# A change to a kernel

A Trainium2 kernel in Tile. Each change is traced through the code before it is run; then its result is given, and at the end why.

## The inputs

From the reference program:

~~~python
D_MODEL = 1024
BATCH = 1
SEQ = 1024
DEPTH = 1
N_MIXERS = 2
FNET_GROUPS = 8
FNET_GROUP_DIM = D_MODEL // FNET_GROUPS
DIFF_HEADS = 8
DK = D_MODEL // (2 * DIFF_HEADS)
DV = 2 * DK
QK_WIDTH = DIFF_HEADS * 2 * DK
V_WIDTH = DIFF_HEADS * DV
Q_BLOCK = 128
ALIBI_MAX_BIAS = 8.0
D_FF = 2816
CONV_WIDTH = 3
LN_EPS = 1e-5
ALPHA = (2.0 * DEPTH) ** 0.25
BETA = (8.0 * DEPTH) ** -0.25
kernel_name = "hybrid_fnet_diffattn_encoder"
_drawn_inputs = setup_inputs
def setup_inputs(seed: int = 0) -> dict:
    key = jax.random.key(seed)
    keys = iter(jax.random.split(key, 64))
    def nrm(shape, scale):
        return jax.random.normal(next(keys), shape, jnp.float32) * scale
    def gain(n):
        return 1.0 + nrm((n,), 0.02)
    d = {}
    d["x"] = nrm((BATCH, SEQ, D_MODEL), 1.0)
    d["c"] = nrm((BATCH, D_MODEL), 1.0)
    def ada(prefix):
        d[prefix + "ada_w"] = nrm((D_MODEL, 6 * D_MODEL), 0.5 * D_MODEL ** -0.5)
        d[prefix + "ada_b"] = nrm((6 * D_MODEL,), 0.01)
    def ln(name):
        d[name + "_g"] = gain(D_MODEL)
        d[name + "_b"] = nrm((D_MODEL,), 0.01)
    def ffn(prefix):
        d[prefix + "ffn_w_up"] = nrm((D_MODEL, 2 * D_FF), BETA * D_MODEL ** -0.5)
        d[prefix + "ffn_conv_w"] = nrm((CONV_WIDTH, 2 * D_FF), CONV_WIDTH ** -0.5)
        d[prefix + "ffn_conv_b"] = nrm((2 * D_FF,), 0.01)
        d[prefix + "ffn_w_down"] = nrm((D_FF, D_MODEL), BETA * D_FF ** -0.5)
    ada("l0_")
    d["l0_fnet_w_out"] = nrm((D_MODEL, D_MODEL), BETA * D_MODEL ** -0.5)
    ln("l0_ln_mix")
    ffn("l0_")
    ln("l0_ln_ffn")
    ada("l1_")
    w_qk = nrm((D_MODEL, 2 * QK_WIDTH), D_MODEL ** -0.5)
    w_v = nrm((D_MODEL, V_WIDTH), BETA * D_MODEL ** -0.5)
    d["l1_attn_w_in"] = jnp.concatenate([w_qk, w_v], axis=1)
    d["l1_attn_lambda_q1"] = nrm((DK,), 0.1)
    d["l1_attn_lambda_k1"] = nrm((DK,), 0.1)
    d["l1_attn_lambda_q2"] = nrm((DK,), 0.1)
    d["l1_attn_lambda_k2"] = nrm((DK,), 0.1)
    d["l1_attn_subln_g"] = gain(DV)
    d["l1_attn_w_out"] = nrm((V_WIDTH, D_MODEL), BETA * V_WIDTH ** -0.5)
    ln("l1_ln_mix")
    ffn("l1_")
    ln("l1_ln_ffn")
    return d
def setup_inputs(seed=0):
    import zlib
    import numpy as np
    out = dict(_drawn_inputs(seed))
    spreads = {}
    factors = {'l0_ada_b': 8.0,
     'l0_ln_mix_g': 7.338,
     'l0_ln_mix_b': 14.852,
     'l0_ffn_conv_b': 64.0,
     'l0_ln_ffn_g': 8.004,
     'l0_ln_ffn_b': 16.336,
     'l0_ffn_w_up': 3.813,
     'l0_ffn_conv_w': 3.782,
     'l0_ffn_w_down': 3.751}
    for name, (base, spread) in spreads.items():
        noise = np.random.default_rng([zlib.crc32(name.encode()), seed]).standard_normal(out[name].shape)
        drawn = base * np.exp(spread * noise) if base else spread * noise
        out[name] = __import__('jax').numpy.asarray(drawn.astype(out[name].dtype))
    for name, factor in factors.items():
        out[name] = (out[name] * factor).astype(out[name].dtype)
    return out
~~~

## The kernel

This version passes the check below.

~~~python
import math
from contextlib import ExitStack
import concourse.bass as bass
import concourse.tile as tile
from concourse import mybir
from concourse._compat import with_exitstack
F32 = mybir.dt.float32
F32R = mybir.dt.float32r
AF = mybir.ActivationFunctionType
ALU = mybir.AluOpType
MS = bass.MemoryType
S = 1024
D = 1024
F = 2816
NB = F // 128
KT = D // 128
ALPHA = 2.0 ** 0.25
EPS = 1e-5
HALF_DC = 0.5 * S / math.sqrt(S * 128.0)
IN_NAMES = (
    "x", "xm", "c", "ada_w", "ada_b", "ada_b2", "w_ab", "w_ny", "mix_g", "mix_b", "w_up", "cw",
    "w_down", "ffn_g", "ffn_b", "dft_odd", "dft_even", "dft_ch", "ny_ch", "ny_mask", "ident",
)
@with_exitstack
def encoder_layer(ctx: ExitStack, tc: tile.TileContext, I, out: bass.AP):
    nc = tc.nc
    act, dve, pool, pe, sp = nc.scalar, nc.vector, nc.gpsimd, nc.tensor, nc.sync
    cp = ctx.enter_context(tc.tile_pool(name="cp", bufs=1))
    sm = ctx.enter_context(tc.tile_pool(name="sm", bufs=6))
    big = ctx.enter_context(tc.tile_pool(name="big", bufs=1))
    dram = ctx.enter_context(tc.tile_pool(name="dram", bufs=1, space=MS.DRAM))
    def slot(i, shape, dt, name):
        return big.tile([128] + list(shape), dt, tag=f"s{i}", name=name)
    x1d = dram.tile([S, D], F32, name="x1d")
    gd = dram.tile([NB, 128, S], F32, name="gd")
    def split(hi, lo, src):
        act.activation(hi, src, AF.Copy)
        dve.tensor_tensor(lo, src, hi, ALU.subtract)
    mhalf = cp.tile([128, 1], F32, name="mhalf")
    pool.memset(mhalf, -0.5)
    ccol = cp.tile([128, KT], F32, name="ccol")
    sp.dma_start(ccol, I["c"])
    pairs = ((0, 4), (2, 6), (1, 5), (3, 7))
    xt = [None] * 8
    for pr in pairs:
        for t in pr[::-1]:
            xt[t] = slot(t, [D], F32, f"x{t}")
            sp.dma_start(xt[t], I["x"][128 * t : 128 * t + 128, :])
    stage_c1 = []
    for i in range(3):
        r = slot(36 + i, [2, 512], F32, f"c1raw{i}")
        sp.dma_start(r, I["dft_odd"][:, 2 * i : 2 * i + 2, :] if i < 2 else I["dft_even"])
        stage_c1.append(r)
    sel = cp.tile([128, 4, 128], F32, name="sel")
    pool.memset(sel, 0.0)
    for i in range(4):
        pool.memset(sel[32 * i : 32 * i + 1, i, :], 1.0)
    ca = cp.tile([128, KT], F32, name="ca")
    act.activation(ca, ccol, AF.Silu)
    cb = cp.tile([128, KT, 32], F32, name="cb")
    dve.tensor_copy(cb, ca.unsqueeze(2).broadcast_to([128, KT, 32]))
    psA = tc.tile_pool(name="psA", bufs=1, space=MS.PSUM)
    ps = psA.__enter__()
    def bank(i, name, shape=(512,)):
        return ps.tile([128] + list(shape), F32, tag=f"b{i}", name=name)
    mod_r, mod_c = {}, {}
    n_aw = [0]
    def ada_load(sec, part=0, parts=1):
        n = 1024 // parts
        abt = cp.tile([128, 256], F32, tag="abt", bufs=2, name=f"abt{sec}_{part}")
        sp.dma_start(abt[:, : n // 4], I["ada_b"][sec] if parts == 1 else I["ada_b2"][sec, part])
        ws = []
        c0 = 1024 * sec + n * part
        for i in range(KT // parts):
            w = slot(31 + n_aw[0] % 3, [parts, n], F32, f"aw{sec}_{part}_{i}")
            n_aw[0] += 1
            rows = I["ada_w"][128 * parts * i : 128 * parts * (i + 1), c0 : c0 + n]
            sp.dma_start(w, rows.rearrange("(k p) n -> p k n", p=128))
            ws += [w[:, k, :] for k in range(parts)]
        return abt, ws, n // 4, f"{sec}_{part}"
    def ada_mm(sec, loaded, col=None):
        abt, ws, q, nm = loaded
        pm = bank(7, f"ada{nm}", (q,))
        for kt in range(KT):
            for g in range(4):
                pe.matmul(pm[32 * g : 32 * g + 32, :], cb[:, kt, :], ws[kt][:, q * g : q * g + q],
                          start=(kt == 0), stop=(kt == KT - 1), tile_position=(0, 32 * g))
        dve.tensor_tensor(abt[:, :q], pm, abt[:, :q], ALU.add)
        mod_r[sec] = abt
        if col is not None:
            nb_ = q // 128
            pt = bank(7, f"adat{nm}", (nb_, 128))
            for b in range(nb_):
                pe.transpose(pt[:, b, :], abt[:, 128 * b : 128 * b + 128], ident)
            dve.tensor_copy(col.rearrange("p (i b) -> p i b", b=nb_), pt.rearrange("p b (i r) -> p i b r", r=32)[:, :, :, 0])
    def row_bcast(sec, dst, get_bank):
        for h in range(2):
            pb = get_bank(f"bc{sec}_{h}")
            for q in range(2):
                pe.matmul(pb[:, 256 * q : 256 * q + 256], sel[:, 2 * h + q, :], mod_r[sec], start=True, stop=True)
            act.activation(dst[:, 512 * h : 512 * h + 512], pb, AF.Copy)
    SH1, SC1, G1, SH2, SC2, G2 = range(6)
    ident = cp.tile([128, 128], F32, name="ident")
    sp.dma_start(ident, I["ident"])
    sc1 = cp.tile([128, 8], F32, name="sc1")
    sc1r = cp.tile([128, 8], F32, name="sc1r")
    for part in range(2):
        cs = slice(4 * part, 4 * part + 4)
        ada_mm(SC1, ada_load(SC1, part, 2), sc1r[:, cs])
        dve.tensor_scalar(sc1[:, cs], sc1r[:, cs], 1.0, None, ALU.add)
    sh1 = cp.tile([128, 8], F32, name="sh1")
    dch = slot(45, [512], F32, "dch")
    sp.dma_start(dch, I["dft_ch"])
    nyr = slot(44, [8, 128], F32, "nyr")
    sp.dma_start(nyr, I["ny_ch"])
    nym = cp.tile([128, 8], F32, name="nym")
    sp.dma_start(nym, I["ny_mask"])
    ada_mm(SH1, ada_load(SH1), sh1)
    shpm = cp.tile([128, 8, 2], F32, name="shpm")
    for k, sgn in ((0, 1.0), (1, -1.0)):
        dve.tensor_scalar(shpm[:, :, k], sh1, sgn * HALF_DC, None, ALU.mult)
    bh = [slot(8 + 2 * t, [D], F32R, f"bh{t}") for t in range(4)]
    bl = [slot(9 + 2 * t, [D], F32R, f"bl{t}") for t in range(4)]
    eh = [[slot(16 + 4 * t + 2 * q, [D], F32R, f"eh{q}{t}") for t in range(2)] for q in range(2)]
    el = [[slot(17 + 4 * t + 2 * q, [D], F32R, f"el{q}{t}") for t in range(2)] for q in range(2)]
    n_f = [0]
    def fold_split(name, a, b, op, h, l, cs):
        v = slot(39 + n_f[0] % 5, [512], F32, f"f{name}_{cs.start}")
        n_f[0] += 1
        dve.tensor_tensor(v, a[:, cs], b[:, cs], op)
        split(h[:, cs], l[:, cs], v)
    for t, t4 in pairs:
        ve = sm.tile([128, 2], F32, tag="ve2", name=f"vea{t}")
        mu = sm.tile([128, 2], F32, tag="mu2", name=f"mua{t}")
        junk = slot(46, [D], F32, f"junk{t}")
        su = sm.tile([128, 2], F32, tag="su2", name=f"sua{t}")
        act.activation(junk, xt[t4], AF.Copy, accum_out=su[:, 0:1])
        dve.tensor_scalar(mu[:, 1:2], su[:, 0:1], -1.0 / D, None, ALU.mult)
        act.activation(junk, xt[t4], AF.Square, bias=mu[:, 1:2], accum_out=su[:, 1:2])
        dve.tensor_scalar(ve[:, 1:2], su[:, 1:2], 1.0 / D, EPS, ALU.mult, ALU.add)
        st = sm.tile([128, 2, 6], F32, tag="st", name=f"sta{t}")
        for q in range(2):
            dve.bn_stats(st[:, q, :], xt[t][:, 512 * q : 512 * q + 512])
        mv = sm.tile([128, 2], F32, tag="mv", name=f"mva{t}")
        dve.bn_aggr(mv, st)
        dve.tensor_scalar(ve[:, 0:1], mv[:, 1:2], EPS, None, ALU.add)
        dve.tensor_scalar(mu[:, 0:1], mv[:, 0:1], -1.0, None, ALU.mult)
        rs = sm.tile([128, 2], F32, tag="rs2", name=f"rsa{t}")
        pool.tensor_tensor(rs, ve, mhalf.broadcast_to([128, 2]), ALU.pow)
        nb = sm.tile([128, 2], F32, tag="nb2", name=f"nba{t}")
        dve.tensor_tensor(nb, mu, rs, ALU.mult)
        for i, tt in enumerate((t, t4)):
            act.activation(xt[tt], xt[tt], AF.Identity, scale=rs[:, i : i + 1], bias=nb[:, i : i + 1])
    c1h, c1l = [], []
    for i in range(3):
        h = slot(25 + 2 * i, [2, 512], F32R, f"c1h{i}")
        l = slot(26 + 2 * i, [2, 512], F32R, f"c1l{i}")
        split(h, l, stage_c1[i])
        c1h.append(h)
        c1l.append(l)
    for c0 in (0, 512):
        cs = slice(c0, c0 + 512)
        for t, t4 in pairs:
            fold_split(f"b{t}", xt[t], xt[t4], ALU.subtract, bh[t], bl[t], cs)
        for t, t4 in pairs:
            dve.tensor_tensor(xt[t][:, cs], xt[t][:, cs], xt[t4][:, cs], ALU.add)
        for p in (0, 1):
            for q, op in ((0, ALU.add), (1, ALU.subtract)):
                fold_split(f"e{q}{p}", xt[p], xt[p + 2], op, eh[q][p], el[q][p], cs)
    dch_hl = slot(24, [2, 512], F32R, "dch_hl")
    dch_h, dch_l = dch_hl[:, 0], dch_hl[:, 1]
    split(dch_h, dch_l, dch)
    nyt = slot(48, [8, 128], F32R, "nyt")
    act.activation(nyt, nyr, AF.Copy)
    w_raw = {}
    w_slots = ((35, 46), (47, 6), (25, 26), (27, 28))
    e_slots = (45, 34, 30, 46)
    def w_load(gp):
        a = slot(w_slots[gp][0], [D], F32, f"wa{gp}")
        b = slot(w_slots[gp][1], [D], F32, f"wb{gp}")
        sp.dma_start(a, I["w_ab"][0, :, gp, :])
        sp.dma_start(b, I["w_ab"][1, :, gp, :])
        w_raw[gp] = (a, b)
    w_load(0)
    w_load(1)
    ada_mm(G1, ada_load(G1))
    g1 = slot(7, [D], F32, "g1")
    row_bcast(G1, g1, lambda n: bank(7, n))
    P_t, Q_t = [None] * 4, [None] * 4
    zt = slot(29, [2, 4, 128], F32R, "zt")
    pool.memset(zt.bitcast(F32), 0.0)
    zn = cp.tile([128, 128], F32R, name="zn")
    pool.memset(zn.bitcast(F32), 0.0)
    dcs = cp.tile([128, 8, 2], F32, name="dcs")
    u5 = cp.tile([128, 2, 8], F32R, name="u5")
    pN = bank(6, "pN")
    n_o = [0]
    def hl3(ps_ap, hi_l, lo_l, hi_r, lo_r, first, last):
        pe.matmul(ps_ap, hi_l, hi_r, start=first, stop=False)
        pe.matmul(ps_ap, hi_l, lo_r, start=False, stop=False)
        pe.matmul(ps_ap, lo_l, hi_r, start=False, stop=last)
    def obank(name):
        n_o[0] += 1
        return bank(n_o[0] % 4, name)
    def mm_odd(c):
        cs = slice(128 * c, 128 * c + 128)
        po = obank(f"po{c}")
        for i, t in enumerate((0, 2, 1, 3)):
            hl3(po, bh[t][:, cs], bl[t][:, cs], c1h[t // 2][:, t % 2, :], c1l[t // 2][:, t % 2, :], i == 0, i == 3)
        return po
    def mm_even(c):
        cs = slice(128 * c, 128 * c + 128)
        pv = obank(f"pe{c}")
        for q in range(2):
            fs = slice(256 * q, 256 * q + 256)
            for t in range(2):
                hl3(pv[:, fs], eh[q][t][:, cs], el[q][t][:, cs], c1h[2][:, t, fs], c1l[2][:, t, fs], t == 0, t == 1)
        return pv
    def odd(u):
        return u.rearrange("p (h i r) -> p h i r", h=2, r=2)[:, :, :, 1]
    def even(u):
        return u.rearrange("p (h i r) -> p r h i", h=2, r=4)[:, 0:4:2]
    uv = {}
    LOOK = 1
    pos_ = {c: mm_odd(c) for c in range(LOOK)}
    for c in range(8):
        pv = mm_even(c)
        po = pos_.pop(c)
        uh = slot(2 * (c % 3), [1024], F32R, f"uh{c}")
        ul = slot(2 * (c % 3) + 1, [1024], F32R, f"ul{c}")
        po_v = po.rearrange("p (h i) -> p h i", h=2)
        pv_v = pv.rearrange("p (q h i) -> p q h i", q=2, h=2)
        sc = sc1[:, c : c + 1]
        act.activation(odd(uh), po_v, AF.Identity, scale=sc)
        dve.scalar_tensor_tensor(odd(ul), po_v, sc, odd(uh), ALU.mult, ALU.subtract)
        for q in range(2):
            act.activation(even(uh)[:, q], pv_v[:, q], AF.Identity, scale=sc)
            dve.scalar_tensor_tensor(even(ul)[:, q], pv_v[:, q], sc, even(uh)[:, q], ALU.mult, ALU.subtract)
        dve.scalar_tensor_tensor(dcs[:, c, :], pv[:, 0:256:128], sc, shpm[:, c, :], ALU.mult, ALU.add)
        dve.tensor_copy(uh[:, 0:1], dcs[:, c, 0:1])
        dve.tensor_tensor(ul[:, 0:1], dcs[:, c, 0:1], uh[:, 0:1], ALU.subtract)
        uv[c] = (uh, ul)
        if c + LOOK < 8:
            pos_[c + LOOK] = mm_odd(c + LOOK)
        for k, u in enumerate((uh, ul)):
            pe.matmul(pN, nyt[:, c, :], u[:, 0:512], start=(c == 0 and k == 0), stop=(c == 7 and k == 1))
        if c % 2 == 0:
            continue
        gp = c // 2
        pp = bank(4, f"pp{gp}")
        pq = bank(5, f"pq{gp}")
        for dst, base, rng in ((pp, 0, slice(0, 512)), (pq, 256, slice(512, 1024))):
            for e in range(2):
                uh, ul = uv[2 * gp + e]
                ls = slice(base + 128 * e, base + 128 * e + 128)
                hl3(dst, dch_h[:, ls], dch_l[:, ls], uh[:, rng], ul[:, rng], e == 0, e == 1)
        P_t[gp] = slot(36 + gp, [2, 512], F32R, f"P{gp}")
        Q_t[gp] = slot(40 + gp, [2, 512], F32R, f"Q{gp}")
        split(P_t[gp][:, 0, :], P_t[gp][:, 1, :], pp)
        pool.memset(Q_t[gp][:, :, 0:1].bitcast(F32), 0.0)
        split(Q_t[gp][:, 0, 1:512], Q_t[gp][:, 1, 1:512], pq[:, 1:512])
    w_load(2)
    w_load(3)
    alt = cp.tile([128, 128], F32R, name="alt")
    act.activation(alt, nyr[:, 0, 0:1].broadcast_to([128, 128]), AF.Copy)
    W = {}
    for gp in range(4):
        a, b = w_raw[gp]
        e = slot(e_slots[gp], [D], F32, f"we{gp}")
        pool.tensor_tensor(e, a, b, ALU.add)
        pool.tensor_tensor(a, a, b, ALU.subtract)
        for k, w in ((0, e), (1, a)):
            dve.tensor_tensor(w, w, g1, ALU.mult)
            h = slot(8 + 4 * gp + 2 * k, [D], F32R, f"wh{gp}_{k}")
            l = slot(9 + 4 * gp + 2 * k, [D], F32R, f"wl{gp}_{k}")
            split(h, l, w)
            W[gp, k] = (h, l)
    split(u5[:, 0, :], u5[:, 1, :], dcs[:, :, 1])
    p5 = bank(4, "p5", (4,))
    for e in range(2):
        ls = slice(128 * e, 128 * e + 128)
        hl3(p5, dch_h[:, ls], dch_l[:, ls], u5[:, 0, e::2], u5[:, 1, e::2], e == 0, e == 1)
    split(zt[:, 0, :, 0], zt[:, 1, :, 0], p5)
    p8 = bank(5, "p8", (8,))
    for k in range(2):
        pe.matmul(p8, alt, u5[:, k, :], start=(k == 0), stop=(k == 1))
    n5 = cp.tile([128, 1], F32, name="n5")
    n5j = cp.tile([128, 8], F32, name="n5j")
    dve.scalar_tensor_tensor(n5j, p8, 1.0, nym, ALU.mult, ALU.mult, accum_out=n5)
    nyk = slot(44, [512], F32R, "nyk")
    for dst, src in ((nyk, pN), (zn[:, 0:1], n5)):
        act.activation(dst, src, AF.Copy)
        dve.tensor_tensor(dst[64:72], src[64:72], dst[64:72], ALU.subtract)
    wr = slot(6, [D], F32, "wnr")
    sp.dma_start(wr, I["w_ny"])
    dve.tensor_tensor(wr, wr, g1, ALU.mult)
    wn = slot(24, [D], F32R, "wn")
    act.activation(wn, wr, AF.Copy)
    dve.tensor_tensor(wn[32:40], wr[32:40], wn[32:40], ALU.subtract)
    sh2 = cp.tile([128, 8], F32, name="sh2")
    ada_mm(SH2, ada_load(SH2), sh2)
    sc2 = cp.tile([128, 8], F32, name="sc2")
    sc2r = cp.tile([128, 8], F32, name="sc2r")
    ada_mm(SC2, ada_load(SC2), sc2r)
    dve.tensor_scalar(sc2, sc2r, 1.0, None, ALU.add)
    mixg = slot(47, [D], F32, "mixg")
    sp.dma_start(mixg, I["mix_g"])
    mixb = slot(46, [D], F32, "mixb")
    sp.dma_start(mixb, I["mix_b"])
    h2t = [slot(k, [S], F32, f"h2t{k}") for k in range(KT)]
    l_g2 = None
    def inv_std(ss, name):
        ve = sm.tile([128, 1], F32, tag="ve", name=f"ve_{name}")
        dve.tensor_scalar(ve, ss, 1.0 / D, EPS, ALU.mult, ALU.add)
        rs = sm.tile([128, 1], F32, tag="rs", name=f"rs_{name}")
        pool.tensor_tensor(rs, ve, mhalf, ALU.pow)
        return rs
    for t in range(4):
        ts_ = slice(128 * t, 128 * t + 128)
        xr = []
        for m, src in ((0, I["x"]), (1, I["xm"])):
            v = slot(25 + (2 * t + m) % 3, [D], F32, f"xr{t}_{m}")
            sp.dma_start(v, src[ts_, :])
            xr.append(v)
        if t == 2:
            l_g2 = ada_load(G2)
        s_ = [slot(28 + (2 * t + m) % 3, [D], F32, f"s{t}_{m}") for m in range(2)]
        sums = [sm.tile([128, 2], F32, tag=f"sum{m}", name=f"sum{t}_{m}") for m in range(2)]
        for h in range(2):
            hs = slice(512 * h, 512 * h + 512)
            pa = bank((4 * t + 2 * h) % 6, f"A{t}_{h}")
            pb = bank((4 * t + 2 * h + 1) % 6, f"B{t}_{h}")
            for gp in range(4):
                hl3(pa, P_t[gp][:, 0, ts_], P_t[gp][:, 1, ts_], W[gp, 0][0][:, hs], W[gp, 0][1][:, hs], gp == 0, False)
            pe.matmul(pa, nyk[:, ts_], wn[:, hs], start=False, stop=True)
            for gp in range(4):
                hl3(pb, Q_t[gp][:, 0, ts_], Q_t[gp][:, 1, ts_], W[gp, 1][0][:, hs], W[gp, 1][1][:, hs],
                    gp == 0, gp == 3 and t > 0)
            if t == 0:
                for gp in range(4):
                    hl3(pb, zt[:, 0, gp, :], zt[:, 1, gp, :], W[gp, 0][0][:, hs], W[gp, 0][1][:, hs], False, False)
                pe.matmul(pb, zn, wn[:, hs], start=False, stop=True)
            for m in range(2):
                dve.scalar_tensor_tensor(xr[m][:, hs], xr[m][:, hs], ALPHA, pa, ALU.mult, ALU.add)
                dve.scalar_tensor_tensor(s_[m][:, hs], pb, (-1.0, 1.0)[m], xr[m][:, hs], ALU.mult, ALU.add,
                                         accum_out=sums[m][:, h : h + 1])
        for m in range(2):
            nm = f"m{t}_{m}"
            x1 = s_[m]
            nmu = sm.tile([128, 1], F32, tag="nmu", name=f"nmu{nm}")
            dve.tensor_scalar(nmu, sums[m][:, 0:1], sums[m][:, 1:2], -1.0 / D, ALU.add, ALU.mult)
            ss = sm.tile([128, 1], F32, tag="ss", name=f"ss{nm}")
            act.activation(xr[m], x1, AF.Square, bias=nmu, accum_out=ss)
            rs = inv_std(ss, nm)
            dve.scalar_tensor_tensor(x1, x1, nmu, mixg, ALU.add, ALU.mult)
            sx = sm.tile([128, 1], F32, tag="sx", name=f"sx{nm}")
            dve.scalar_tensor_tensor(x1, x1, rs, mixb, ALU.mult, ALU.add, accum_out=sx)
            pool.dma_start(x1d[512 * m + 128 * t : 512 * m + 128 * t + 128, :], x1)
            nmu2 = sm.tile([128, 1], F32, tag="nmu2", name=f"nmv{nm}")
            dve.tensor_scalar(nmu2, sx, -1.0 / D, None, ALU.mult)
            hh = slot((35, 48)[m], [D], F32, f"h{nm}")
            ss2 = sm.tile([128, 1], F32, tag="ss2", name=f"st{nm}")
            act.activation(hh, x1, AF.Square, bias=nmu2, accum_out=ss2)
            rs2 = inv_std(ss2, "h" + nm)
            nb = sm.tile([128, 1], F32, tag="nb", name=f"nb{nm}")
            dve.tensor_tensor(nb, nmu2, rs2, ALU.mult)
            dve.tensor_scalar(hh, x1, rs2, nb, ALU.mult, ALU.add)
            for q in range(2):
                pt = bank(6 + q, f"tr{nm}_{q}", (4, 128))
                for b in range(4):
                    k = 4 * q + b
                    pe.transpose(pt[:, b, :], hh[:, 128 * k : 128 * k + 128], ident)
                for b in range(4):
                    k = 4 * q + b
                    if m == 0:
                        parts = [(h2t[k][:, ts_], pt[:, b, :])]
                    elif t == 0:
                        parts = [(h2t[k][:, 512:513], pt[:, b, 0:1]), (h2t[k][:, 897:1024][:, ::-1], pt[:, b, 1:128])]
                    else:
                        parts = [(h2t[k][:, 897 - 128 * t : 1025 - 128 * t][:, ::-1], pt[:, b, :])]
                    for dst, src in parts:
                        if b == 3:
                            act.activation(dst, src, AF.Identity, scale=sc2[:, k : k + 1], bias=sh2[:, k : k + 1])
                        else:
                            dve.tensor_scalar(dst, src, sc2[:, k : k + 1], sh2[:, k : k + 1], ALU.mult, ALU.add)
    T_slots = list(range(8, 24)) + list(range(36, 44)) + [24, 44, 25, 26]
    B = {(kh, ph): [h2t[4 * kh + q][:, 512 * ph : 512 * ph + 512] for q in range(4)] for kh in range(2) for ph in range(2)}
    ops = {}
    def t_op(name, n, pieces):
        hi, lo = [], []
        for i in range(2):
            h = slot(T_slots[4 * n + 2 * i], [2, 512], F32R, f"T{name}h{i}")
            l = slot(T_slots[4 * n + 2 * i + 1], [2, 512], F32R, f"T{name}l{i}")
            for q in range(2):
                split(h[:, q, :], l[:, q, :], pieces[2 * i + q])
                hi.append(h[:, q, :])
                lo.append(l[:, q, :])
        ops[name] = (hi, lo)
    def comb(name, x, y, op, sl):
        out_ = []
        for i in range(2):
            v = slot(sl + i, [2, 512], F32, f"{name}_{i}")
            for q in range(2):
                pool.tensor_tensor(v[:, q, :], x[2 * i + q], y[2 * i + q], op)
                out_.append(v[:, q, :])
        return out_
    cw = cp.tile([128, NB, 2, 4], F32, name="cw")
    sp.dma_start(cw, I["cw"])
    raws = {}
    def up_load(j):
        sl = (45, 27) if j == 0 else ((29, 30) if j % 2 else (27, 28))
        raws[j] = []
        for q in range(2):
            r = slot(sl[q], [4, 256], F32, f"wu{j}_{q}")
            sp.dma_start(r, I["w_up"][j, q])
            raws[j].append(r)
    up_load(0)
    up_load(1)
    raw0 = raws[0]
    a0 = {}
    for n, (kh, v) in enumerate(((0, 0), (0, 1), (1, 0), (1, 1))):
        o = slot(T_slots[24 + n], [2, 4, 128], F32R, f"a0_{n}")
        split(o[:, 0], o[:, 1], raw0[kh][:, :, 128 * v : 128 * v + 128])
        a0[kh, v] = o
    t_op("B11", 0, B[0, 0])
    t_op("B21", 1, B[1, 0])
    ada_mm(G2, l_g2)
    t_op("B12", 5, B[0, 1])
    t_op("B22", 2, B[1, 1])
    psA.__exit__(None, None, None)
    psB = tc.tile_pool(name="psB", bufs=8, space=MS.PSUM)
    psb = psB.__enter__()
    def gated(j, u_v, u_g):
        tv = []
        for v, u in ((0, u_v), (1, u_g)):
            tt = slot(3 + (2 * j + v) % 3, [S], F32, f"t{j}_{v}")
            w = cw[:, j, v, :]
            act.activation(tt, u, AF.Identity, scale=w[:, 1:2], bias=w[:, 3:4])
            dve.scalar_tensor_tensor(tt[:, 1:S], u[:, 0 : S - 1], w[:, 0:1], tt[:, 1:S], ALU.mult, ALU.add)
            dve.scalar_tensor_tensor(tt[:, 0 : S - 1], u[:, 1:S], w[:, 2:3], tt[:, 0 : S - 1], ALU.mult, ALU.add)
            tv.append(tt)
        act.activation(tv[1], tv[1], AF.Gelu)
        gg = u_g
        dve.tensor_tensor(gg[:, 0:513], tv[0][:, 0:513], tv[1][:, 0:513], ALU.mult)
        dve.tensor_tensor(gg[:, 513:1024][:, ::-1], tv[0][:, 513:1024], tv[1][:, 513:1024], ALU.mult)
        pool.dma_start(gd[j], gg)
    u0 = []
    acc0 = {}
    for ph in range(2):
        for v in range(2):
            acc = psb.tile([128, 512], F32, tag="x", name=f"x0_{ph}{v}")
            for kh in range(2):
                o = a0[kh, v]
                th, tl = ops[("B11", "B12", "B21", "B22")[2 * kh + ph]]
                for kt in range(4):
                    hl3(acc, o[:, 0, kt, :], o[:, 1, kt, :], th[kt], tl[kt], kh == 0 and kt == 0, kh == 1 and kt == 3)
            acc0[ph, v] = acc
    T1 = comb("T1", B[0, 1], B[0, 0], ALU.subtract, 31)
    T2 = comb("T2", B[1, 1], T1, ALU.subtract, 33)
    t_op("T2", 4, T2)
    t_op("T1", 3, T1)
    T3 = comb("T3", B[1, 1], B[0, 1], ALU.subtract, 31)
    T4 = comb("T4", T2, B[1, 0], ALU.subtract, 46)
    t_op("T3", 5, T3)
    t_op("T4", 6, T4)
    for v in range(2):
        u = slot(v, [S], F32, f"u0_{v}")
        for ph in range(2):
            act.activation(u[:, 512 * ph : 512 * ph + 512], acc0[ph, v], AF.Copy)
        u0.append(u)
    gated(0, u0[0], u0[1])
    A_slots = [33, 34, 35, 45, 46, 47, 48]
    for j in range(1, NB):
        if j > 1:
            up_load(j)
        raw = raws[j]
        A11, A21 = raw[0][:, :, 0:128], raw[0][:, :, 128:256]
        A12, A22 = raw[1][:, :, 0:128], raw[1][:, :, 128:256]
        S12 = slot(31, [2, 4, 128], F32, f"S12_{j}")
        S34 = slot(32, [2, 4, 128], F32, f"S34_{j}")
        S1, S2, S3, S4 = S12[:, 0], S12[:, 1], S34[:, 0], S34[:, 1]
        pool.tensor_tensor(S1, A21, A22, ALU.add)
        pool.tensor_tensor(S2, S1, A11, ALU.subtract)
        pool.tensor_tensor(S3, A11, A21, ALU.subtract)
        pool.tensor_tensor(S4, A12, S2, ALU.subtract)
        def product(n, a, tname):
            o = slot(A_slots[n], [2, 4, 128], F32R, f"a{j}_{n}")
            split(o[:, 0], o[:, 1], a)
            acc = psb.tile([128, 512], F32, tag="x", name=f"x{j}_{n}")
            th, tl = ops[tname]
            for kt in range(4):
                hl3(acc, o[:, 0, kt, :], o[:, 1, kt, :], th[kt], tl[kt], kt == 0, kt == 3)
            return acc
        p12 = slot(6, [2, 512], F32, f"p12_{j}")
        u34 = slot(7, [2, 512], F32, f"u34_{j}")
        p1, u2, u3, u4 = p12[:, 0], p12[:, 1], u34[:, 0], u34[:, 1]
        uv_ = slot((2 * j) % 3, [S], F32, f"uv{j}")
        ug_ = slot((2 * j + 1) % 3, [S], F32, f"ug{j}")
        x = product(0, A11, "B11")
        act.activation(p1, x, AF.Copy)
        x = product(1, S2, "T2")
        dve.tensor_tensor(u2, x, p1, ALU.add)
        x5 = product(2, S1, "T1")
        dve.tensor_tensor(u4, x5, u2, ALU.add)
        x = product(3, A12, "B21")
        dve.tensor_tensor(uv_[:, 0:512], x, p1, ALU.add)
        x = product(4, S3, "T3")
        dve.tensor_tensor(u3, x, u2, ALU.add)
        dve.tensor_tensor(ug_[:, 512:], x5, u3, ALU.add)
        x = product(5, S4, "B22")
        dve.tensor_tensor(uv_[:, 512:], x, u4, ALU.add)
        x = product(6, A22, "T4")
        dve.tensor_tensor(ug_[:, 0:512], u3, x, ALU.subtract)
        gated(j, uv_, ug_)
    psB.__exit__(None, None, None)
    psc = ctx.enter_context(tc.tile_pool(name="psC", bufs=8, space=MS.PSUM))
    bt = [T_slots[4 * n + i] for n in (0, 4, 3, 1, 5, 2) for i in range(4)]
    wd_slots = bt[:22]
    g2 = slot(bt[22], [D], F32, "g2")
    row_bcast(G2, g2, lambda n: psc.tile([128, 512], F32, tag="o", name=n))
    wd = [None] * NB
    w_hi, w_lo, g_pair = {}, {}, {}
    hi_slots, lo_slots = (35, 45, 46, 25), (47, 48, 29, 26)
    n_w = [0]
    def w_split(k, c0):
        i = n_w[0] % 4
        n_w[0] += 1
        h = slot(hi_slots[i], [D], F32R, f"wdh{c0}_{k}")
        l = slot(lo_slots[i], [D], F32R, f"wdl{c0}_{k}")
        split(h, l, wd[k])
        w_hi[k], w_lo[k] = h, l
    def g_split(k, c0):
        i = (k // 2) % 2
        raw = slot(33 + i, [2, 512], F32, f"gr{c0}_{k}")
        pool.dma_start(raw, gd[k : k + 2, :, c0 : c0 + 512].rearrange("k p c -> p k c"))
        gh = slot((27, 31)[i], [2, 512], F32R, f"gh{c0}_{k}")
        gl = slot((28, 32)[i], [2, 512], F32R, f"gl{c0}_{k}")
        split(gh, gl, raw)
        for q in range(2):
            g_pair[k + q] = (gh[:, q, :], gl[:, q, :])
    for k in range(NB):
        w = slot(wd_slots[k], [D], F32, f"wd{k}")
        sp.dma_start(w, I["w_down"][128 * k : 128 * k + 128, :])
        pool.tensor_tensor(w, w, g2, ALU.mult)
        wd[k] = w
    ffg = slot(44, [D], F32, "ffg")
    sp.dma_start(ffg, I["ffn_g"])
    ffb = slot(30, [D], F32, "ffb")
    sp.dma_start(ffb, I["ffn_b"])
    TAIL = 4
    for half in range(2):
        c0 = 512 * half
        acc = [[psc.tile([128, 512], F32, tag="o", name=f"o{half}_{m}_{h}") for h in range(2)] for m in range(4)]
        def mm(m, h, k):
            ms, hs = slice(128 * m, 128 * m + 128), slice(512 * h, 512 * h + 512)
            hl3(acc[m][h], g_pair[k][0][:, ms], g_pair[k][1][:, ms], w_hi[k][:, hs], w_lo[k][:, hs], k == 0, k == NB - 1)
        for k in range(NB):
            if k % 2 == 0:
                g_split(k, c0)
            w_split(k, c0)
            if k < NB - TAIL:
                for m in range(4):
                    for h in range(2):
                        mm(m, h, k)
        for m in range(4):
            row = slice(c0 + 128 * m, c0 + 128 * m + 128)
            nm = f"f{half}{m}"
            xr = slot((4 * half + m) % 2, [D], F32, f"xf{nm}")
            sp.dma_start(xr, x1d[row, :])
            s_ = slot(2 + (4 * half + m) % 3, [D], F32, f"s{nm}")
            st = sm.tile([128, 2, 6], F32, tag="st", name=f"st{nm}")
            for h in range(2):
                hs = slice(512 * h, 512 * h + 512)
                for k in range(NB - TAIL, NB):
                    mm(m, h, k)
                dve.scalar_tensor_tensor(s_[:, hs], xr[:, hs], ALPHA, acc[m][h], ALU.mult, ALU.add)
                dve.bn_stats(st[:, h, :], s_[:, hs])
            mv = sm.tile([128, 2], F32, tag="mv", name=f"mv{nm}")
            dve.bn_aggr(mv, st)
            ve = sm.tile([128, 1], F32, tag="ve", name=f"ve{nm}")
            dve.tensor_scalar(ve, mv[:, 1:2], EPS, None, ALU.add)
            rs = sm.tile([128, 1], F32, tag="rs", name=f"rs{nm}")
            pool.tensor_tensor(rs, ve, mhalf, ALU.pow)
            dve.scalar_tensor_tensor(s_, s_, mv[:, 0:1], ffg, ALU.subtract, ALU.mult)
            dve.scalar_tensor_tensor(s_, s_, rs, ffb, ALU.mult, ALU.add)
            sp.dma_start(out[row, :], s_)
def _constants():
    import numpy as np
    scale = 1.0 / math.sqrt(S * 128.0)
    n = np.arange(S // 2)[:, None]
    def cs(k, f):
        return f(2.0 * np.pi * ((n * k[None, :]) % S) / S) * scale
    k1 = np.arange(1, 512, 2)
    odd = np.concatenate([cs(k1, np.cos), cs(k1, np.sin)], 1)
    k0 = np.arange(0, 512, 4)
    c0 = cs(k0, np.cos)
    alt = ((-1.0) ** n[:, 0]) * scale
    dc = 0.5 * (scale + alt)
    ny = 0.5 * (alt - scale)
    c0[:, 0] = dc
    s0 = cs(k0, np.sin)
    s0[:, 0] = ny
    k2 = np.arange(2, 512, 4)
    even = np.concatenate([c0, s0, cs(k2, np.cos), cs(k2, np.sin)], 1)[:256]
    dft_odd = odd.reshape(4, 128, 512).transpose(1, 0, 2)
    dft_even = even.reshape(2, 128, 512).transpose(1, 0, 2)
    d = np.arange(128)[:, None]
    j = np.arange(64)[None, :]
    ang = 2.0 * np.pi * ((d * j) % 128) / 128.0
    ch = np.zeros((128, 2, 2, 128))
    for e in range(2):
        ch[:, 0, e, 64 * e : 64 * e + 64] = np.cos(ang)
        ch[:, 1, e, 64 * e : 64 * e + 64] = np.sin(ang)
    nyc = np.zeros((128, 8, 128))
    for g in range(8):
        for r in (0, 32, 64):
            nyc[:, g, r + g] = (-1.0) ** np.arange(128)
    nym = np.zeros((128, 8))
    for g in range(8):
        nym[[g, 32 + g, 64 + g], g] = 1.0
    f = np.float32
    return {
        "dft_odd": np.ascontiguousarray(dft_odd, f),
        "dft_even": np.ascontiguousarray(dft_even, f),
        "dft_ch": np.ascontiguousarray(ch.reshape(128, 512), f),
        "ny_ch": np.ascontiguousarray(nyc, f),
        "ny_mask": np.ascontiguousarray(nym, f),
        "ident": np.eye(128, dtype=f),
    }
def _order():
    return list(range(513)) + list(range(1023, 512, -1))
def arrange(i):
    import numpy as np
    def rows(v):
        return np.ascontiguousarray(np.broadcast_to(v, (128, v.shape[0])))
    x = i["x"][0]
    wo = i["l0_fnet_w_out"].reshape(8, 128, D)
    wa = wo[:, 0:64]
    wb = np.zeros_like(wa)
    wb[:, 1:] = wo[:, :64:-1]
    w_ab = np.stack([w.reshape(4, 128, D).transpose(1, 0, 2) for w in (wa, wb)])
    w_ny = np.zeros((128, D), wo.dtype)
    for r in (0, 32, 64):
        w_ny[r : r + 8] = wo[:, 64]
    wu = i["l0_ffn_w_up"].reshape(2, 4, 128, 2, NB, 128)
    cw = np.concatenate([i["l0_ffn_conv_w"], i["l0_ffn_conv_b"][None]], 0).reshape(4, 2, NB, 128)
    a = {
        "x": x,
        "xm": x[_order()[512:]],
        "c": i["c"].reshape(KT, 128).T,
        "ada_w": i["l0_ada_w"],
        "ada_b": np.repeat(i["l0_ada_b"].reshape(6, 4, 256), 32, axis=1),
        "ada_b2": np.repeat(i["l0_ada_b"].reshape(6, 2, 4, 128), 32, axis=2),
        "w_ab": w_ab,
        "w_ny": w_ny,
        "mix_g": rows(i["l0_ln_mix_g"]),
        "mix_b": rows(i["l0_ln_mix_b"]),
        "w_up": wu.transpose(4, 0, 2, 1, 3, 5).reshape(NB, 2, 128, 4, 256),
        "cw": cw.transpose(3, 2, 1, 0),
        "w_down": i["l0_ffn_w_down"],
        "ffn_g": rows(i["l0_ln_ffn_g"]),
        "ffn_b": rows(i["l0_ln_ffn_b"]),
    }
    a.update(_constants())
    return {k: np.ascontiguousarray(a[k]) for k in IN_NAMES}
def kernel(**inputs):
    import numpy as _np
    import concourse.bacc as _bacc
    import concourse.tile as _tile
    from concourse.bass_utils import run_bass_kernel_spmd as _run
    arrays = arrange({k: _np.asarray(v) for k, v in inputs.items()})
    nc = _bacc.Bacc("TRN2", target_bir_lowering=False, num_devices=1)
    aps = {
        k: nc.dram_tensor(f"in_{k}_dram", a.shape, mybir.dt.from_np(a.dtype), kind="ExternalInput").ap()
        for k, a in arrays.items()
    }
    out = nc.dram_tensor("out_0_dram", (S, D), F32, kind="ExternalOutput").ap()
    with _tile.TileContext(nc) as tc:
        encoder_layer(tc, aps, out)
    r = _run(nc, [{f"in_{k}_dram": a for k, a in arrays.items()}], core_ids=[0])
    return r.results[0]["out_0_dram"][_order()].reshape(1, S, D)
~~~

## The check

Each version is built for the chip and then run in the instruction-level simulator with its race detector on. The run must end, and the outputs must be finite and agree with the reference within bounds. A version can fail by a data race, a semaphore race, a deadlock, NaN or inf, wrong values, a read of memory that it has not written, or a refusal by the build. The simulator fills memory that was never written with NaN and refuses most reads of bytes that still belong to an earlier tile. Tile gives a tile its slot at its first write; tiles of one tag take their slots in the order in which the code first writes them, while other ready work may be reordered; a deadlock over slots is found when the kernel is built.

## Change 1, to the kernel above

~~~diff
--- before.py
+++ after.py
@@ -19,7 +19,7 @@
 HALF_DC = 0.5 * S / math.sqrt(S * 128.0)
 IN_NAMES = (
     "x", "xm", "c", "ada_w", "ada_b", "ada_b2", "w_ab", "w_ny", "mix_g", "mix_b", "w_up", "cw",
-    "w_down", "ffn_g", "ffn_b", "dft_odd", "dft_even", "dft_ch", "ny_ch", "ny_mask", "ident",
+    "w_down", "ffn_g", "ffn_b", "dft_seq", "dft_ch", "ny_ch", "ny_mask", "ident",
 )
 @with_exitstack
 def encoder_layer(ctx: ExitStack, tc: tile.TileContext, I, out: bass.AP):
@@ -46,11 +46,17 @@
         for t in pr[::-1]:
             xt[t] = slot(t, [D], F32, f"x{t}")
             sp.dma_start(xt[t], I["x"][128 * t : 128 * t + 128, :])
-    stage_c1 = []
+    c1h, c1l = [], []
     for i in range(3):
-        r = slot(36 + i, [2, 512], F32, f"c1raw{i}")
-        sp.dma_start(r, I["dft_odd"][:, 2 * i : 2 * i + 2, :] if i < 2 else I["dft_even"])
-        stage_c1.append(r)
+        for hl, lst in ((0, c1h), (1, c1l)):
+            r = slot(25 + 2 * i + hl, [2, 512], F32R, f"c1_{i}_{hl}")
+            pool.dma_start(r, I["dft_seq"][hl, i])
+            lst.append(r)
+    dch_hl = slot(24, [2, 512], F32R, "dch_hl")
+    nyt = slot(48, [8, 128], F32R, "nyt")
+    pool.dma_start(dch_hl, I["dft_ch"])
+    pool.dma_start(nyt, I["ny_ch"])
+    dch_h, dch_l = dch_hl[:, 0], dch_hl[:, 1]
     sel = cp.tile([128, 4, 128], F32, name="sel")
     pool.memset(sel, 0.0)
     for i in range(4):
@@ -72,7 +78,7 @@
         ws = []
         c0 = 1024 * sec + n * part
         for i in range(KT // parts):
-            w = slot(31 + n_aw[0] % 3, [parts, n], F32, f"aw{sec}_{part}_{i}")
+            w = slot((31, 32, 33, 34, 35, 47)[n_aw[0] % (6 if sec < 2 else 3)], [parts, n], F32, f"aw{sec}_{part}_{i}")
             n_aw[0] += 1
             rows = I["ada_w"][128 * parts * i : 128 * parts * (i + 1), c0 : c0 + n]
             sp.dma_start(w, rows.rearrange("(k p) n -> p k n", p=128))
@@ -109,10 +115,6 @@
         ada_mm(SC1, ada_load(SC1, part, 2), sc1r[:, cs])
         dve.tensor_scalar(sc1[:, cs], sc1r[:, cs], 1.0, None, ALU.add)
     sh1 = cp.tile([128, 8], F32, name="sh1")
-    dch = slot(45, [512], F32, "dch")
-    sp.dma_start(dch, I["dft_ch"])
-    nyr = slot(44, [8, 128], F32, "nyr")
-    sp.dma_start(nyr, I["ny_ch"])
     nym = cp.tile([128, 8], F32, name="nym")
     sp.dma_start(nym, I["ny_mask"])
     ada_mm(SH1, ada_load(SH1), sh1)
@@ -132,32 +134,30 @@
     for t, t4 in pairs:
         ve = sm.tile([128, 2], F32, tag="ve2", name=f"vea{t}")
         mu = sm.tile([128, 2], F32, tag="mu2", name=f"mua{t}")
-        junk = slot(46, [D], F32, f"junk{t}")
-        su = sm.tile([128, 2], F32, tag="su2", name=f"sua{t}")
-        act.activation(junk, xt[t4], AF.Copy, accum_out=su[:, 0:1])
-        dve.tensor_scalar(mu[:, 1:2], su[:, 0:1], -1.0 / D, None, ALU.mult)
-        act.activation(junk, xt[t4], AF.Square, bias=mu[:, 1:2], accum_out=su[:, 1:2])
-        dve.tensor_scalar(ve[:, 1:2], su[:, 1:2], 1.0 / D, EPS, ALU.mult, ALU.add)
-        st = sm.tile([128, 2, 6], F32, tag="st", name=f"sta{t}")
-        for q in range(2):
-            dve.bn_stats(st[:, q, :], xt[t][:, 512 * q : 512 * q + 512])
-        mv = sm.tile([128, 2], F32, tag="mv", name=f"mva{t}")
-        dve.bn_aggr(mv, st)
-        dve.tensor_scalar(ve[:, 0:1], mv[:, 1:2], EPS, None, ALU.add)
-        dve.tensor_scalar(mu[:, 0:1], mv[:, 0:1], -1.0, None, ALU.mult)
+        if t in (0, 2):
+            junk = slot(46, [D], F32, f"junk{t}")
+            su = sm.tile([128, 2], F32, tag="su2", name=f"sua{t}")
+            act.activation(junk, xt[t4], AF.Copy, accum_out=su[:, 0:1])
+            dve.tensor_scalar(mu[:, 1:2], su[:, 0:1], -1.0 / D, None, ALU.mult)
+            act.activation(junk, xt[t4], AF.Square, bias=mu[:, 1:2], accum_out=su[:, 1:2])
+            dve.tensor_scalar(ve[:, 1:2], su[:, 1:2], 1.0 / D, EPS, ALU.mult, ALU.add)
+            todo = ((0, t),)
+        else:
+            todo = ((1, t4), (0, t))
+        for i, tt in todo:
+            st = sm.tile([128, 2, 6], F32, tag="st", name=f"sta{tt}")
+            for q in range(2):
+                dve.bn_stats(st[:, q, :], xt[tt][:, 512 * q : 512 * q + 512])
+            mv = sm.tile([128, 2], F32, tag="mv", name=f"mva{tt}")
+            dve.bn_aggr(mv, st)
+            dve.tensor_scalar(ve[:, i : i + 1], mv[:, 1:2], EPS, None, ALU.add)
+            dve.tensor_scalar(mu[:, i : i + 1], mv[:, 0:1], -1.0, None, ALU.mult)
         rs = sm.tile([128, 2], F32, tag="rs2", name=f"rsa{t}")
         pool.tensor_tensor(rs, ve, mhalf.broadcast_to([128, 2]), ALU.pow)
         nb = sm.tile([128, 2], F32, tag="nb2", name=f"nba{t}")
         dve.tensor_tensor(nb, mu, rs, ALU.mult)
-        for i, tt in enumerate((t, t4)):
-            act.activation(xt[tt], xt[tt], AF.Identity, scale=rs[:, i : i + 1], bias=nb[:, i : i + 1])
-    c1h, c1l = [], []
-    for i in range(3):
-        h = slot(25 + 2 * i, [2, 512], F32R, f"c1h{i}")
-        l = slot(26 + 2 * i, [2, 512], F32R, f"c1l{i}")
-        split(h, l, stage_c1[i])
-        c1h.append(h)
-        c1l.append(l)
+        act.activation(xt[t4], xt[t4], AF.Identity, scale=rs[:, 1:2], bias=nb[:, 1:2])
+        dve.tensor_scalar(xt[t], xt[t], rs[:, 0:1], nb[:, 0:1], ALU.mult, ALU.add)
     for c0 in (0, 512):
         cs = slice(c0, c0 + 512)
         for t, t4 in pairs:
@@ -167,11 +167,6 @@
         for p in (0, 1):
             for q, op in ((0, ALU.add), (1, ALU.subtract)):
                 fold_split(f"e{q}{p}", xt[p], xt[p + 2], op, eh[q][p], el[q][p], cs)
-    dch_hl = slot(24, [2, 512], F32R, "dch_hl")
-    dch_h, dch_l = dch_hl[:, 0], dch_hl[:, 1]
-    split(dch_h, dch_l, dch)
-    nyt = slot(48, [8, 128], F32R, "nyt")
-    act.activation(nyt, nyr, AF.Copy)
     w_raw = {}
     w_slots = ((35, 46), (47, 6), (25, 26), (27, 28))
     e_slots = (45, 34, 30, 46)
@@ -181,11 +176,11 @@
         sp.dma_start(a, I["w_ab"][0, :, gp, :])
         sp.dma_start(b, I["w_ab"][1, :, gp, :])
         w_raw[gp] = (a, b)
+    g1 = slot(7, [D], F32, "g1")
+    ada_mm(G1, ada_load(G1))
+    row_bcast(G1, g1, lambda n: bank(7, n))
     w_load(0)
     w_load(1)
-    ada_mm(G1, ada_load(G1))
-    g1 = slot(7, [D], F32, "g1")
-    row_bcast(G1, g1, lambda n: bank(7, n))
     P_t, Q_t = [None] * 4, [None] * 4
     zt = slot(29, [2, 4, 128], F32R, "zt")
     pool.memset(zt.bitcast(F32), 0.0)
@@ -262,7 +257,7 @@
     w_load(2)
     w_load(3)
     alt = cp.tile([128, 128], F32R, name="alt")
-    act.activation(alt, nyr[:, 0, 0:1].broadcast_to([128, 128]), AF.Copy)
+    act.activation(alt, nyt[:, 0, 0:1].broadcast_to([128, 128]), AF.Copy)
     W = {}
     for gp in range(4):
         a, b = w_raw[gp]
@@ -270,7 +265,7 @@
         pool.tensor_tensor(e, a, b, ALU.add)
         pool.tensor_tensor(a, a, b, ALU.subtract)
         for k, w in ((0, e), (1, a)):
-            dve.tensor_tensor(w, w, g1, ALU.mult)
+            pool.tensor_tensor(w, w, g1, ALU.mult)
             h = slot(8 + 4 * gp + 2 * k, [D], F32R, f"wh{gp}_{k}")
             l = slot(9 + 4 * gp + 2 * k, [D], F32R, f"wl{gp}_{k}")
             split(h, l, w)
@@ -303,27 +298,25 @@
     sc2r = cp.tile([128, 8], F32, name="sc2r")
     ada_mm(SC2, ada_load(SC2), sc2r)
     dve.tensor_scalar(sc2, sc2r, 1.0, None, ALU.add)
+    ada_mm(G2, ada_load(G2))
     mixg = slot(47, [D], F32, "mixg")
     sp.dma_start(mixg, I["mix_g"])
     mixb = slot(46, [D], F32, "mixb")
     sp.dma_start(mixb, I["mix_b"])
     h2t = [slot(k, [S], F32, f"h2t{k}") for k in range(KT)]
-    l_g2 = None
     def inv_std(ss, name):
         ve = sm.tile([128, 1], F32, tag="ve", name=f"ve_{name}")
         dve.tensor_scalar(ve, ss, 1.0 / D, EPS, ALU.mult, ALU.add)
         rs = sm.tile([128, 1], F32, tag="rs", name=f"rs_{name}")
         pool.tensor_tensor(rs, ve, mhalf, ALU.pow)
         return rs
-    for t in range(4):
+    for t in (1, 2, 3, 0):
         ts_ = slice(128 * t, 128 * t + 128)
         xr = []
         for m, src in ((0, I["x"]), (1, I["xm"])):
             v = slot(25 + (2 * t + m) % 3, [D], F32, f"xr{t}_{m}")
             sp.dma_start(v, src[ts_, :])
             xr.append(v)
-        if t == 2:
-            l_g2 = ada_load(G2)
         s_ = [slot(28 + (2 * t + m) % 3, [D], F32, f"s{t}_{m}") for m in range(2)]
         sums = [sm.tile([128, 2], F32, tag=f"sum{m}", name=f"sum{t}_{m}") for m in range(2)]
         for h in range(2):
@@ -364,7 +357,7 @@
             rs2 = inv_std(ss2, "h" + nm)
             nb = sm.tile([128, 1], F32, tag="nb", name=f"nb{nm}")
             dve.tensor_tensor(nb, nmu2, rs2, ALU.mult)
-            dve.tensor_scalar(hh, x1, rs2, nb, ALU.mult, ALU.add)
+            act.activation(hh, x1, AF.Identity, scale=rs2, bias=nb)
             for q in range(2):
                 pt = bank(6 + q, f"tr{nm}_{q}", (4, 128))
                 for b in range(4):
@@ -379,7 +372,7 @@
                     else:
                         parts = [(h2t[k][:, 897 - 128 * t : 1025 - 128 * t][:, ::-1], pt[:, b, :])]
                     for dst, src in parts:
-                        if b == 3:
+                        if b % 2:
                             act.activation(dst, src, AF.Identity, scale=sc2[:, k : k + 1], bias=sh2[:, k : k + 1])
                         else:
                             dve.tensor_scalar(dst, src, sc2[:, k : k + 1], sh2[:, k : k + 1], ALU.mult, ALU.add)
@@ -424,7 +417,6 @@
         a0[kh, v] = o
     t_op("B11", 0, B[0, 0])
     t_op("B21", 1, B[1, 0])
-    ada_mm(G2, l_g2)
     t_op("B12", 5, B[0, 1])
     t_op("B22", 2, B[1, 1])
     psA.__exit__(None, None, None)
@@ -619,10 +611,15 @@
     for g in range(8):
         nym[[g, 32 + g, 64 + g], g] = 1.0
     f = np.float32
+    def parts(v):
+        v = np.ascontiguousarray(v, f)
+        m, e = np.frexp(v)
+        hi = np.ldexp(np.rint(m * 4096.0) / 4096.0, e).astype(f)
+        return hi, v - hi
+    seq = np.stack([dft_odd[:, 0:2], dft_odd[:, 2:4], dft_even])
     return {
-        "dft_odd": np.ascontiguousarray(dft_odd, f),
-        "dft_even": np.ascontiguousarray(dft_even, f),
-        "dft_ch": np.ascontiguousarray(ch.reshape(128, 512), f),
+        "dft_seq": np.stack(parts(seq)),
+        "dft_ch": np.stack(parts(ch.reshape(128, 512)), 1),
         "ny_ch": np.ascontiguousarray(nyc, f),
         "ny_mask": np.ascontiguousarray(nym, f),
         "ident": np.eye(128, dtype=f),
~~~

### Trace

1. The hunks in order.
 - IN_NAMES: `dft_seq` replaces `dft_odd`/`dft_even`.
 - The c1 tables (tags s25..s30), `dch_hl` (s24) and `nyt` (s48) now come by `pool.dma_start` straight into F32R tiles. Stages s36–38, s44 and s45 go.
 - `ada_load` rotates 31,32,33,34,35,47 for sections 0 and 1, else 31–33.
 - Statistics: pairs 1 and 3 use bn_stats for both tiles; half the normalising moves to the vector engine.
 - G1's load, matmuls and broadcast (bank 7, s7) now precede `w_load(0)` and `w_load(1)`.
 - `alt` reads `nyt`; the multiply by `g1` moves to gpsimd.
 - `ada_mm(G2, ...)` moves ahead of the mixing loop.
 - That loop runs `t in (1, 2, 3, 0)`, changing the order of tags s25–s30 and banks 0–5.
 - `hh` is made by an activation; odd `b` evacuates on the scalar engine.
 - Host: `parts` builds hi/lo tables.

2. Table shapes. `dft_odd` is (128,4,512), so its two halves and `dft_even` are each (128,2,512). `seq` is (3,128,2,512) and `np.stack(parts(seq))` is (2,3,128,2,512). `I["dft_seq"][hl, i]` is therefore (128,2,512), matching `[2, 512]` tiles. `dft_ch` stacks on axis 1 to (128,2,512), matching `dch_hl`. `ny_ch` is (128,8,128).

3. Is a float32 source into an F32R tile a legal DMA? The Trainium skill's DMA page says a float32r destination always casts, and casting belongs to the gpsimd queue. `pool.dma_start` is that queue. The hi part is rounded to 12 bits before upload; lo is rounded by the cast. `nyt` holds 0 and ±1, so it stays exact.

4. Moved reads of the tables. `nyt[:, 0, 0:1]` equals the old `nyr[:, 0, 0:1]`: group 0 writes column 0 with (-1)^p. `nyt` sits in s48, whose next tile is `hh` for m=1, written far later than `alt`. `dch_hl` in s24 is followed by `wn`, written after `p5`'s matmuls. Both reads precede their successors without a cycle.

5. `ada_load` rotation. SC1 has two parts of 4 tiles and SH1 has 8, giving n_aw 0..15 over six tags. G1 begins at 16 and uses only 31–33. Tag s35 next holds `wa0` and s47 holds `wa1`; both wait for SH1's matmuls, which depend on neither. Tag s34 next holds `we1`. No order is inverted.

6. Statistics loop. For t=0 and 2, column 1 of `ve`/`mu` comes from the activations and column 0 from `todo = ((0, t),)`. For t=1 and 3, `todo` writes columns 1 and 0. Each column is written before `pool.tensor_tensor(rs, ve, ...)`. The new `dve.tensor_scalar(xt[t], ...)` takes two float32 pointer scalars and SBUF data, which is legal.

7. G1 and G2 moves. `g1` takes s7 after x7's last fold; its later readers are the gpsimd multiplies and `wr`, all before `h2t7`. G2's `abt` is the seventh and last of tag `abt` (bufs=2), so nothing displaces it before `row_bcast(G2, ...)`. Its `pm` uses bank 7 ahead of the `tr` tiles there. These close.

8. The mixing loop, columns first. With m=1 the mirrored ranges are 769..896 for t=1, 641..768 for t=2, 513..640 for t=3, and 512 plus 897..1023 for t=0. All are covered once in any order.

9. The loop's slots, by hand.
 - `xr` at 25+(2t+m)%3: t=1 gives 27,25; t=2 gives 26,27; t=3 gives 25,26; t=0 gives 25,26.
 - `s_` at 28+(2t+m)%3: t=1 gives 30,28; t=2 gives 29,30; t=3 gives 28,29; t=0 gives 28,29.
 - Banks A,B: t=1 gives 4,5 then 0,1; t=2 gives 2,3 then 4,5; t=3 gives 0,1 then 2,3; t=0 gives 0,1 then 2,3.

 Repeated tags for t=3 and t=0 remove overlap. What else lives in s28–s30 at this point?

10. `zt = slot(29, [2, 4, 128], F32R, "zt")` lives in s29. It is first written by `pool.memset(zt.bitcast(F32), 0.0)`, once `c1_2_0` is released, and then by `split(zt[:, 0, :, 0], ...)`. Its last readers are inside the loop: `if t == 0:` with `hl3(pb, zt[:, 0, gp, :], zt[:, 1, gp, :], ...)`, for h=0 and h=1. Pool `big` has bufs=1, so s29 goes to the next tile only after both groups have run.

11. Before the change, t=0 came first. `s0_1` (s29) waited for the h=1 matmuls on bank 3, which needed nothing from it. That order closes.

12. After the change, the next tile of s29 is `s2_0` (t=2, m=0). Its first write is `dve.scalar_tensor_tensor(s_[m][:, hs], pb, ...)`, and it needs `zt` released, hence the t=0 matmuls. Can those run ahead of t=2? `B0_0` is in bank 1, tag b1. In code order b1 holds `B1_1` (t=1, h=1: (4+2+1)%6=1), then `B3_0` (13%6=1), then `B0_0`. `B3_0` is released only after both of its readers, which write `s3_0` and `s3_1`. `s3_1` is in s29, behind `s2_0`.

13. The ring is thus: `s2_0` waits for `zt`'s release; `zt` waits for the matmuls into `B0_0`; `B0_0` waits for bank 1 from `B3_0`; `B3_0` waits for the write of `s3_1`; `s3_1` waits for s29 from `s2_0`. Reordering other ready work breaks no link, since each is either a data read or first-write order within one tag.

14. Could `B0_0` use another bank, or `s2_0` another slot? Tag `b1` and tag `s29` are single-buffered (`psA` and `big` both have bufs=1). No alternative exists. `s2_0` also holds up t=2's own `B2_0` in bank 3, which `B3_1` and `B0_1` follow, so a second ring passes through h=1.

15. Remaining places. `act.activation(hh, x1, AF.Identity, scale=rs2, bias=nb)` computes the same value as before, up to rounding. The `b % 2` choice only moves PSUM reads between two engines that may read PSUM; Tile orders same-bank pairs. The gpsimd multiplies touch SBUF only.

16. Weighing. The tables, statistics and moved loads hold up. The reordered loop makes `zt` outlive the point where s29 is needed by `s2_0`, and the only work that frees it stands behind s29 again. This ring exists on every schedule, and slot deadlocks are found when the kernel is built. The forecast is a deadlock, met before any value is computed.

Verdict before the run: it deadlocks (chance of passing: 3 in 100).

### Result

The version deadlocked.

~~~text
DeadlockException: Deadlock detected!
Tile B3_1_1543 (needed by I-1557, InstMatmult from kernel.py::194) is waiting for a slot of tag 'b3' of pool 'psA' (bufs=1); all of that tag's slots are held by B2_0_1358.
Tile xr3_1_1505 (needed by I-1506, InstDMACopy from kernel.py::318) is waiting for a slot of tag 's26' of pool 'big' (bufs=1); all of that tag's slots are held by xr2_0_1349.
Tile a0_0_1855 (needed by I-1856, InstActivation from kernel.py::37) is waiting for a slot of tag 's24' of pool 'big' (bufs=1); all of that tag's slots are held by wn_1012.
Tile a0_1_1858 (needed by I-1859, InstActivation from kernel.py::37) is waiting for a slot of tag 's44' of pool 'big' (bufs=1); all of that tag's slots are held by nyk_1004.
Tile s2_0_1353 (needed by I-1385, InstTensorScalarPtr from kernel.py::338) is waiting for a slot of tag 's29' of pool 'big' (bufs=1); all of that tag's slots are held by zt_522.
Tile xr0_0_1657 (needed by I-1658, InstDMACopy from kernel.py::318) is waiting for a slot of tag 's25' of pool 'big' (bufs=1); all of that tag's slots are held by xr3_0_1503.
Tile wu0_1_1849 (needed by I-1850, InstDMACopy from kernel.py::408) is waiting for a slot of tag 's27' of pool 'big' (bufs=1); all of that tag's slots are held by xr2_1_1351.
Tile A0_0_1665 (needed by I-1667, InstMatmult from kernel.py::194) is waiting for a slot of tag 'b0' of pool 'psA' (bufs=1); all of that tag's slots are held by A3_0_1511.
Tile B0_0_1666 (needed by I-1680, InstMatmult from kernel.py::194) is waiting for a slot of tag 'b1' of pool 'psA' (bufs=1); all of that tag's slots are held by B3_0_1512.
Tile A0_1_1709 (needed by I-1711, InstMatmult from kernel.py::194) is waiting for a slot of tag 'b2' of pool 'psA' (bufs=1); all of that tag's slots are held by A3_1_1542.
If the tiles on a line above must be live at the same time, raise bufs= for their tag or give some of them another tag.
  line 675, in kernel: with _tile.TileContext(nc) as tc:
~~~

## Trying a fix

Step 13 found this ring: `s2_0` waits on tag `s29`, held by `zt`, `B0_0` on `b1`, held by `B3_0`. Step 14's second ring shows as `B3_1` on `b3`, held by `B2_0`. Tag `s34`, idle after `we1` until `T2_1`, can hold `zt` through the loop.

~~~diff
--- before.py
+++ after.py
@@ -183,6 +183,4 @@
     w_load(1)
     P_t, Q_t = [None] * 4, [None] * 4
-    zt = slot(29, [2, 4, 128], F32R, "zt")
-    pool.memset(zt.bitcast(F32), 0.0)
     zn = cp.tile([128, 128], F32R, name="zn")
     pool.memset(zn.bitcast(F32), 0.0)
@@ -271,4 +269,6 @@
             split(h, l, w)
             W[gp, k] = (h, l)
+    zt = slot(34, [2, 4, 128], F32R, "zt")
+    pool.memset(zt.bitcast(F32), 0.0)
     split(u5[:, 0, :], u5[:, 1, :], dcs[:, :, 1])
     p5 = bank(4, "p5", (4,))
~~~

`zt` is now first written after `we1`, whose splits need no mixing work, and before the split of `p5`. `s2_0` then waits only for `c1_2_0`, and each pass depends on earlier passes alone. `T2_1` follows `zt` in `s34` after the loop. No tag or byte is added. The remaining risk is something that the deadlock hid: the casting loads, the host's rounding or a race. Nothing in the code points to one. Chance of passing: 88 in 100.

The patched version passed the check.

The run confirms that moving `zt` to `s34` cures the deadlock, and that the change's other hunks pass together with it; none was tested alone, and the patched version was not run on a chip. The clearing of `zt` now waits for the release of `we1` in place of that of `c1_2_0`. The forecast's "waits only for `c1_2_0`" holds for the slot; the write also needs `B2_0`'s matmuls. By the code `s45`, idle between `we0` and `wu0_0`, would also do; it was not tried.

## Why change 1 failed

The deciding rule comes from the Tile rules under "The check": tiles of one tag are first written in code order, whatever other ready work is reordered. With bufs=1, a tile can therefore be freed only if the work that frees it needs none of its tag's later tiles, directly or through other tags. Before the change, t=0 came first, so `zt` had its last read before any later pass needed `s29`.

On a chip. The build stops while the instructions are being ordered, so no program exists and nothing reaches a chip.

The trace in hindsight. Steps 10 to 13 decided it: the last read of `zt` at t=0, `s2_0` due before it, and the passing of bank 1. Step 14's second ring holds too: tag b3 passes from `B2_0` to `B3_1` to `B0_1`, since (8+1)%6, (12+3)%6 and (0+3)%6 are all 3.

The deadlock left the hi/lo tables, gpsimd loads, statistics and G1/G2 moves of steps 2 to 7 untested. The patched version keeps them all, together with the loop order `(1, 2, 3, 0)`, and passes.

To carry over. When a loop's trips are reordered, list each tile written before the loop and read inside it, and check whether a trip now ahead of its last read needs the slot that it holds, while that read waits, directly or through other tags, for that trip.
